# A change to a kernel

A Trainium2 kernel in raw Bass. Each change is traced through the code before it is run; then its result is given, and at the end why.

## The inputs

From the reference program:

~~~python
D_MODEL = 1024
BATCH = 1
SEQ = 512
DEPTH = 2
GRID_W = 64
CTX_LEN = 256
N_MOD = 9
D_FF = 2816
MACARON = 0.5
A_HEADS = 8
QK_NOPE = 64
QK_ROPE = 32
V_DIM = 64
Q_RANK = 384
KV_RANK = 256
A_WIDTH = A_HEADS * V_DIM
ATTN_SCALE = 1.0 / math.sqrt(QK_NOPE + QK_ROPE)
ROPE_BASE = 10000.0
Q_BLOCK = 128
CHUNK = 128
B_GROUPS = 4
B_GROUP_CH = 128
B_WIDTH = B_GROUPS * B_GROUP_CH
OFF_KV = Q_RANK
OFF_KR = Q_RANK + KV_RANK
OFF_B = OFF_KR + QK_ROPE
IN_E = OFF_B + 2 * B_WIDTH
CONV_W = 31
LN_EPS = 1e-5
RMS_EPS = 1e-6
ALPHA = (2 * DEPTH) ** 0.25
BETA = (8 * DEPTH) ** -0.25
N_EVEN = (DEPTH + 1) // 2
N_ODD = DEPTH // 2
_first_inputs = first_inputs
_narrow_inputs = first_inputs
DEPTH_2 = 1
GLA_HEADS = 4
GLA_DK = 128
GLA_DV = 128
GLA_RANK = 16
GLA_TAU = 16.0
GLA_CHUNK = 16
DIL_PATTERNS = ((128, 1), (512, 4), (2048, 16))
DIL_GROUPS = 3
DIL_HEADS = 4
DIL_DH = 128
DIL_BLOCK = 128
N_GROUPS = 4
EXPERTS_PER_GROUP = 8
N_EXPERTS = N_GROUPS * EXPERTS_PER_GROUP
TOP_K = 2
def setup_inputs(seed=0):
    out = dict(first_inputs(seed))
    for name, value in second_inputs(seed + 1).items():
        if name != "x":
            out[name + "_2"] = value
    return out
def setup_inputs(seed=0):
    import zlib
    import numpy as np
    out = dict(_drawn_inputs(seed))
    spreads = {}
    factors = {'gla_out_norm_g_2': 3.579,
     'dil_q_norm_g_2': 8.0,
     'dil_k_norm_g_2': 8.0,
     'b_branch_gate_2': 8.0,
     'b_router_group_2': 6.793,
     'b_router_expert_2': 6.36,
     'norm2_g_2': 2.827}
    for name, (base, spread) in spreads.items():
        noise = np.random.default_rng([zlib.crc32(name.encode()), seed]).standard_normal(out[name].shape)
        drawn = base * np.exp(spread * noise) if base else spread * noise
        out[name] = jnp.asarray(drawn.astype(out[name].dtype))
    for name, factor in factors.items():
        out[name] = (out[name] * factor).astype(out[name].dtype)
    return out
~~~

## The kernel

This version passes the check below. Parts that the changes do not touch are left out, as marked.

~~~python
import math
from contextlib import ExitStack
import concourse.bass as bass
from concourse import mybir
P = 128
ACT = mybir.ActivationFunctionType
ALU = mybir.AluOpType
AXX = mybir.AxisListType.X
F32 = mybir.dt.float32
F32R = mybir.dt.float32r
U32 = mybir.dt.uint32
I32 = mybir.dt.int32
D = 1024
KD = D // P
S = 512
# ... lines 16 to 35 left out
NCH = S // GC
# ... lines 37 to 42 left out
SLOTS = 4
SLOT = 2048
BLOCK = 32
# ... lines 46 to 54 left out
NCOL = _at
COL_TILES = -(-NCOL // P)
LOG_EXP = "natural_log_exp_and_others"
class Core:
    def sem(self, name):
        s = self.nc.alloc_semaphore(name)
        self.stage_sems.append(s)
        return s
# ... lines 63 to 67 left out
    def __init__(self, layer, first, count, conds, early=False):
        self.layer, self.first, self.count, self.conds, self.early = layer, first, count, conds, early
FIRST_MOD = 12
# ... lines 71 to 88 left out
class WeightRing:
    def __init__(self, ring, landed):
        self.ring, self.landed = ring, landed
        self.sections, self.total, self.issued, self.taken, self.entered = [], 0, 0, 0, 0
# ... lines 93 to 96 left out
    def _load(self, sp, n, i, r):
        base, per, _, _, source = self.sections[n]
        slot = (base + r) % SLOTS
        if not isinstance(i, int):
            sem, value = self.used[n](i, r - SLOTS) if r >= SLOTS else self.used[n](i - 1, r - SLOTS + per)
# ... lines 102 to 112 left out
        for n, (base, per, bodies, tail, _) in enumerate(self.sections):
# ... lines 114 to 134 left out
    def ahead(self, sp, *used):
        for fn in used:
            self.enter(fn)
        base, per, bodies, tail, _ = self.sections[self.entered - 1]
        self.issue(sp, base + per * bodies + tail + SLOTS)
    def take(self, eng):
        g = self.taken
        self.taken += 1
        eng.wait_ge(self.landed[g % SLOTS], 16 * (g // SLOTS + 1))
        return self.ring[:, g % SLOTS, :]
    def take_in_loop(self, eng, i, r, per=SLOTS):
        g = self.taken + r
        eng.wait_ge(self.landed[g % SLOTS], (16 * per // SLOTS) * i + 16 * (g // SLOTS + 1))
# ... lines 148 to 150 left out
    def landed_at(self, eng, g, i=0, per=0):
        eng.wait_ge(self.landed[g % SLOTS], (16 * per // SLOTS) * i + 16 * (g // SLOTS + 1))
# ... lines 153 to 161 left out
def sweep(w, cols=256):
# ... lines 163 to 174 left out
def plan_weights(k):
    a, w = k.a, k.weights
    def first_mod(view, i, r):
        rows = rows_of(a["w_mod"][0])
        if r < KD:
            return view[:, 0:2 * D].rearrange("p (k n) -> p k n", k=1), rows[:, r:r + 1, 0:2 * D]
        kk = 2 * (r - KD)
        return wide(view, D, 2), rows[:, kk:kk + 2, 2 * D:3 * D]
    w.plan(0, FIRST_MOD, first_mod, per=FIRST_MOD)
# ... lines 184 to 217 left out
    def pw(view, i, r):
        at = (1 - r % 2) * D + (r // 2) * 256 + i * 512
# ... lines 220 to 231 left out
    def merge(view, i, r):
        if r < 2:
            return wide(view), rows_of(a["w_branch_gate_2"][0])[:, :, span(i * 256 + D * r, 256)]
# ... lines 235 to 242 left out
def finish_modulation(dve, link, mod, cols, b_mod, first, last, conds):
    for w in range(conds):
        link(dve.tensor_tensor(mod[:, w, 8 * first:8 * last], cols[:, 8 * first:8 * last, w], b_mod[:, 8 * first:8 * last], ALU.add))
    for idx in range(first, last):
        x = mod[:, 0:conds, 8 * idx:8 * idx + 8]
        if idx in (1, 4, 7):
            link(dve.tensor_scalar(x, x, 1.0, None, ALU.add))
        if idx in (2, 8):
            link(dve.tensor_scalar(x, x, 0.5, None, ALU.mult))
def load_and_modulate(k, chosen, gate_rows):
    nc, a, W = k.nc, k.a, k.weights
    NT = T0 // P
# ... lines 255 to 278 stand in the diff
        @block.sync
        def _(sp):
            for name in FIRST:
                sp.dma_start(vec[COLUMN[name]:COLUMN[name] + KD, 0, :], k.flat[name]).then_inc(s_first, 16)
# ... lines 283 to 289 stand in the diff
            pool.memset(k.rms_eps[:], RMS_EPS).then_inc(s_clear, 1)
            pool.memset(vec[:, COL_TILES - 1, :], 0.0).then_inc(s_zero, 1)
            pool.wait_ge(s_zero, 1)
            n = 0
            for name, count in VECTORS:
                if name in FIRST:
                    continue
                done = 0
                while done < count:
                    row = COLUMN[name] + done
                    m = min(P - row % P, count - done)
                    pool.dma_start(vec[row % P:row % P + m, row // P, :], k.flat[name][done:done + m, :]).then_inc(s_vec, 16)
# ... lines 302 to 304 left out
            pool.wait_ge(s_con, 16)
            for i in range(0, P, BLOCK):
                pool.tensor_copy(k.fold[i:i + BLOCK, :], k.ident[i:i + BLOCK, i:i + BLOCK]).then_inc(s_fold, 1)
        @block.tensor
        def _(pe):
            def turn_vectors(c, at):
                return pe.transpose(half(6)[:, at:at + P], vec[:, c, :], k.ident[:])
            def turn_tokens(j):
                t, h = divmod(j, 2)
                if j % 4 == 0:
                    pe.wait_ge(s_x[j // 4], 16)
                if j >= 3:
                    pe.wait_ge((s_xa, s_xd)[(j - 3) % 2], (j - 3) // 2 + 1)
                for c in range(4):
# ... lines 319 to 338 stand in the diff
                    pe.wait_ge(s_vec, 16 * k.n_vec)
                    pe.wait_ge(s_silu, 1)
                    for c in range(4):
                        ins = turn_vectors(c, c * P)
                    ins.then_inc(s_vt, 1)
                if n == KD - 1:
                    pe.wait_ge(s_vc, 1)
# ... lines 346 to 425 stand in the diff
def unread(k):
    return k.PS[2][:, 7 * P:]
def split_product(pe, bank, w_hi, w_lo, x_hi, x_lo, halves, start, stop):
    passes = ((w_hi, x_hi), (w_hi, x_lo), (w_lo, x_hi))
    for n, (w, x) in enumerate(passes):
        for at, width in halves:
            ins = pe.matmul(bank[:, at:at + width], w, x[:, at:at + width],
                            start=start and n == 0, stop=stop and n == len(passes) - 1)
    return ins
class ColumnSums:
# ... lines 436 to 438 left out
    def dve(self, dve, acc, q, done):
# ... lines 440 to 442 left out
        for x in range(conds):
            dve.wait_ge(self.s_turn, done * conds + (x + 1))
            ins = dve.tensor_reduce(self.partial[:, x, span(2 * q, 2), :], self.spare[:, x, :].rearrange("p (h b c) -> p h b c", h=2, c=BLOCK),
                                    AXX, ALU.add)
            ins.then_inc(self.s_red, 1)
    def pe(self, pe, out, chunks, done):
        pe.wait_ge(self.s_red, chunks * self.conds)
        for b in range(P // BLOCK):
            ins = pe.matmul(out[b * BLOCK:(b + 1) * BLOCK], self.k.fold[:], self.partial[:, :, 0:2 * chunks, b], start=True, stop=True)
        ins.then_inc(done, 1)
def ffn_stage(k, name, l, s, idx, segments, extra=None, norm=None, gate=None):
    nc, W = k.nc, k.weights
# ... lines 455 to 458 left out
    assert per % SLOTS == 0 and FREST >= 4
    with ExitStack() as st:
        sb = lambda n, shape, dt: st.enter_context(nc.sbuf_tensor(f"{name}_{n}", shape, dt))
        h_hi, h_lo = sb("h_hi", [P, KD, T], F32R), sb("h_lo", [P, KD, T], F32R)
        f_hi, f_lo = sb("hidden_hi", [P, FG, T], F32R), sb("hidden_lo", [P, FG, T], F32R)
        w_hi, w_lo = sb("weights_hi", [P, 2, SLOT], F32R), sb("weights_lo", [P, 2, SLOT], F32R)
        tmp = sb("swiglu", [P, 2, T], F32)
        sem = lambda n: k.sem(f"{name}_{n}")
        s_hi, s_lo, s_mod, s_xhi, s_xlo, s_tile, s_silu, s_mul, s_fhi, s_flo, s_scaled, s_add = (
            sem("weights_hi"), sem("weights_lo"), sem("modulated"), sem("h_hi"), sem("h_lo"), sem("tiles"), sem("silu"), sem("product"),
            sem("hidden_hi"), sem("hidden_lo"), sem("scaled"), sem("added"))
        s_nrm, s_xn = sem("x_scaled"), sem("x_normed")
        s_acc, s_col, s_ch, s_sum = sem("modulation_sums"), sem("modulation_columns"), sem("chain"), sem("x_sum")
        s_gcol, s_gate = sem("gate_columns"), sem("gate_ready")
        A, conds = (extra.count, extra.conds) if extra else (0, 0)
        if extra:
            acc, turned = sb("modulation_acc", [P, conds, 256], F32), sb("modulation_turned", [P, conds, 256], F32)
            sums = ColumnSums(k, sem, sb("partial_sums", [P, conds, 2 * (FGS + 1) * A, P // BLOCK], F32), conds, turned)
        cols = k.PS[3][:, T0:T0 + 144].rearrange("p (m w) -> p m w", w=2)
# ... lines 478 to 481 left out
        def _(sp):
# ... lines 483 to 489 left out
            W.ahead(sp, lambda i, r: (s_lo, r + 1), used(0, FG), used(FGS, FREST))
# ... lines 491 to 497 left out
        def _(pe):
            def group(i, n):
                for c in range(n + 4):
                    pe.wait_ge(s_lo, i * CH + (c + 1))
# ... lines 502 to 505 left out
                    def free(b):
                        f = 2 * (c // 2) + b
                        m = 2 * (c - n) + b
                        if c >= n and m < 2:
                            pe.wait_ge(s_silu, i * FG + (n - 1 + b))
                        elif c >= n or (c % 2 == 0 and f < 2):
                            pe.wait_ge(s_add, i * KD + ((m if c >= n else f) - 1 + CREDIT))
                        elif c % 2 == 0:
                            pe.wait_ge(s_silu, i * FG + (f - 1))
# ... lines 515 to 519 left out
                    if c == 1 and gate:
                        pe.wait_ge(s_gate, 1)
# ... lines 522 to 528 left out
                                pe.wait_ge(s_flo, i * FG + (kk + 1))
                            for b in range(2):
                                ins = step(b, kk)
                                if kk == rows - 1:
                                    ins.then_inc(s_tile, 1)
                    else:
                        for b in range(2):
                            free(b)
                            for kk in range(rows):
                                ins = step(b, kk)
                            ins.then_inc(s_tile, 1)
# ... lines 540 to 546 stand in the diff
                group(i, FG)
            group(FGS, FREST)
            if extra:
                first = 2 * extra.first
                sums.pe(pe, cols[:, first:first + 2 * (FGS + 1) * A, :].rearrange("p m w -> p w m"), (FGS + 1) * A, s_col)
        @block.scalar
        def _(act):
            def chunk_hi(i, c, n):
                rows = KD if c < n or c >= CH else n
                raw = W.take_in_loop(act, i, 2 + group_loads(n, extra).index(("ffn", c)) if c > 1 or i else c, per)
                act.activation(w_hi[:, c % 2, 0:rows * 256], raw[:, 0:rows * 256], ACT.Copy).then_inc(s_hi, 1)
            def group(i, n, last=False):
                for c in range(n + 4):
                    if c < n:
                        for b in range(2):
                            f = 2 * (c // 2) + b
                            if c % 2 == 0:
# ... lines 564 to 566 left out
                                act.activation(tmp[:, b, :], G[b][:, 0:T], ACT.Silu).then_inc(s_silu, 1)
# ... lines 568 to 570 left out
                    if not last or c + 2 < n + 4:
                        act.wait_ge(s_tile, i * (2 * CH) + (2 * c + 2))
                        chunk_hi(i, c + 2, n)
            chunk_hi(0, 0, FG)
# ... lines 575 to 584 left out
            chunk_hi(0, 1, FG)
            with act.Fori(0, FGS) as i:
                group(i, FG)
            group(FGS, FREST, last=True)
        @block.vector
        def _(dve):
            def chunk_lo(i, c, n):
                rows = KD if c < n or c >= CH else n
                dve.wait_ge(s_hi, i * CH + (c + 1))
                raw = W.slot(2 + group_loads(n, extra).index(("ffn", c)) if c > 1 else c)
                dve.tensor_tensor(w_lo[:, c % 2, 0:rows * 256], raw[:, 0:rows * 256],
                                  w_hi[:, c % 2, 0:rows * 256].bitcast(F32), ALU.subtract).then_inc(s_lo, 1)
            def group(i, n, last=False):
                for c in range(n + 4):
                    for b in range(2):
# ... lines 600 to 609 left out
                        elif c % 2:
                            dve.wait_ge(s_silu, i * FG + (f + 1))
# ... lines 612 to 614 left out
                            dve.tensor_tensor(f_lo[:, f, :], tmp[:, b, :], f_hi[:, f, :].bitcast(F32), ALU.subtract).then_inc(s_flo, 1)
# ... lines 616 to 652 left out
            for kk in range(KD):
# ... lines 654 to 658 left out
                dve.tensor_tensor(h_lo[:, kk, :], tmp[:, kk % 2, :], h_hi[:, kk, :].bitcast(F32), ALU.subtract).then_inc(s_xlo, 1)
            n = [0]
            if gate:
                dve.wait_ge(s_gcol, 1)
                finish_modulation(dve, lambda ins: chained(dve, s_ch, n, ins), mod, cols, k.b_mod(l), idx + 2, idx + 3, conds)
                dve.sem_inc(s_gate, 1)
# ... lines 665 to 675 left out
class Ledger:
    def __init__(self, k):
        self.sem = {n: [k.sem(f"norm_{n}{u}") for u in range(2)] for n in STEPS}
        self.chain, self.cols, self.rescaled, self.kept = (k.sem(f"norm_{n}") for n in ("chain", "columns", "rescaled", "kept"))
        self.done = {n: 0 for n in STEPS}
        self.norms, self.n_kept, self.n = 0, 0, [0]
class Boundary:
    def __init__(self, k, st, name, ledger, columns, bufs, operand, keeps=True, **changed):
        sb = lambda n: st.enter_context(k.nc.sbuf_tensor(f"{name}_{n}", [P, KD], F32))
# ... lines 685 to 688 left out
        self.base = dict(ledger.done)
# ... lines 690 to 702 left out
    def wait_columns(self, eng):
        eng.wait_ge(self.ledger.cols, self.nth)
# ... lines 705 to 712 left out
    def half(self, u):
        return slice(HALF * u, HALF * u + HALF)
# ... lines 715 to 773 left out
        at = self.half(u)
# ... lines 775 to 800 left out
class Modulated(Boundary):
    def __init__(self, k, st, name, ledger, l, idx, ln, bufs, operand, bias=None):
        super().__init__(k, st, name, ledger, [k.col[:, COLUMN[n] + ln:COLUMN[n] + ln + KD] for n in ("ln_g", "ln_b")], bufs, operand)
        self.mod, self.idx, self.bias = k.mod[l], idx, bias
    def columns(self, dve):
        link = lambda ins: chained(dve, self.ledger.chain, self.ledger.n, ins)
# ... lines 807 to 816 left out
        dve.sem_inc(self.ledger.cols, 1)
class Activated(Boundary):
# ... lines 819 to 828 left out
        for kk in range(KD):
# ... lines 830 to 840 left out
    def columns(self, dve):
        dve.sem_inc(self.ledger.cols, 1)
# ... lines 843 to 854 left out
        at = self.half(u)
        self.inc(dve.tensor_tensor(self.h_lo[:, kk, at], self.z[:, kk % 4, :], self.h_hi[:, kk, at].bitcast(F32), ALU.subtract), "lo", u)
class Twice(Boundary):
# ... lines 858 to 860 left out
    def columns(self, dve):
        dve.sem_inc(self.ledger.cols, 1)
# ... lines 863 to 878 left out
        for kk in range(KD):
# ... lines 880 to 896 left out
        at = self.half(u)
# ... lines 898 to 901 left out
        for kk in range(KD):
# ... lines 903 to 907 left out
class Opening:
    def region(self, w, c):
        return w[:, SLOT * (c % 2):SLOT * (c % 2) + SLOT]
    def pe_head(self, pe, nb, during):
        k = self.k
        for u in range(2):
            for c in range(2):
                hi, lo = (wide(self.region(w, c)) for w in (self.w_hi, self.w_lo))
                at = nb.half(u)
                pe.wait_ge(self.s_lo, c + 1)
# ... lines 918 to 929 left out
class Ffn(Opening):
    def __init__(self, k, st, name, l, s, idx, extra, bufs, base, partial=None):
        self.k, self.idx, self.extra, self.base, self.mod = k, idx, extra, base, k.mod[l]
        self.h_hi, self.h_lo, self.f_hi, self.f_lo, self.w_hi, self.w_lo, self.tmp, self.acc = bufs
# ... lines 934 to 936 left out
        sem = lambda n: k.sem(f"{name}_{n}")
        (self.s_hi, self.s_lo, self.s_mod, self.s_xhi, self.s_xlo, self.s_tile, self.s_silu, self.s_mul, self.s_fhi, self.s_flo, self.s_scaled,
         self.s_add) = (sem("weights_hi"), sem("weights_lo"), sem("modulated"), sem("h_hi"), sem("h_lo"), sem("tiles"), sem("silu"),
                        sem("product"), sem("hidden_hi"), sem("hidden_lo"), sem("scaled"), sem("added"))
        self.s_nrm, self.s_xn, self.s_acc, self.s_col, self.s_ch, self.s_sum = (
            sem("x_scaled"), sem("x_normed"), sem("modulation_sums"), sem("modulation_columns"), sem("chain"), sem("x_sum"))
        self.n = [0]
        self.cols = k.PS[3][:, T0:T0 + 144].rearrange("p (m w) -> p m w", w=2)
# ... lines 945 to 969 left out
        first, chunks = 2 * self.extra.first, (FGS + 1) * self.A
        self.sums.pe(pe, self.cols[:, first:first + 2 * chunks, 0:1].rearrange("p m w -> p w m"), chunks, self.s_col)
    def pe_chunk(self, pe, i, n, c, x_ready=None):
        k = self.k
        G, U, Y = k.PS[0:2], k.PS[2:4], k.PS[0:2]
        pe.wait_ge(self.s_lo, i * CH + (c + 1))
        rows = KD if c < n else n
        hi, lo = (wide(self.region(w, c), 256, rows) for w in (self.w_hi, self.w_lo))
        x_hi, x_lo = (self.h_hi, self.h_lo) if c < n else (self.f_hi, self.f_lo)
        bank = (Y if c >= n else U if c % 2 else G)
        def free(b):
            f = 2 * (c // 2) + b
            m = 2 * (c - n) + b
            if c >= n and m < 2:
                pe.wait_ge(self.s_silu, i * FG + (n - 1 + b))
            elif c >= n or (c % 2 == 0 and f < 2):
                pe.wait_ge(self.s_add, i * KD + ((m if c >= n else f) - 1 + self.CREDIT))
            elif c % 2 == 0:
                pe.wait_ge(self.s_silu, i * FG + (f - 1))
# ... lines 989 to 1014 left out
    def pe_tail(self, pe, nb, during):
        pe.wait_ge(self.s_silu, FGS * FG + FREST)
# ... lines 1017 to 1034 left out
        rows = KD if c < n or c >= CH else n
        raw = self.raw(act, i, c, n)
        act.activation(self.region(self.w_hi, c)[:, 0:rows * 256], raw[:, 0:rows * 256], ACT.Copy).then_inc(self.s_hi, 1)
    def act_tail_hi(self, act, t):
        raw = self.raw(act, FGS, FREST + t, FREST)
# ... lines 1040 to 1054 left out
    def act_group(self, act, i, n, last=False, first=False, tail=False):
# ... lines 1056 to 1075 left out
        rows = KD if c < n or c >= CH else n
# ... lines 1077 to 1104 left out
        before = sum(extras_of(n, self.extra)[:c])
# ... lines 1106 to 1119 left out
    def dve_group(self, dve, i, n, last=False, first=False, tail=False, between=lambda c: None):
# ... lines 1121 to 1141 left out
        first = self.extra.first
# ... lines 1143 to 1148 left out
class Projection:
    def __init__(self, k, st, name, source, bufs, base):
        self.k, self.source, self.base = k, source, base
        self.x_hi, self.x_lo, self.w_hi, self.w_lo = bufs
        sem = lambda n: k.sem(f"{name}_{n}")
        self.s_xhi, self.s_xlo, self.s_hi, self.s_lo = sem("x_hi"), sem("x_lo"), sem("weights_hi"), sem("weights_lo")
        self.loads = 4
    PIECES = 2
# ... lines 1157 to 1161 left out
    def piece(self, view, x):
# ... lines 1163 to 1172 left out
        raw = self.k.weights.landed_at(act, self.base)
# ... lines 1174 to 1176 left out
        raw = self.k.weights.ring[:, self.base % SLOTS, :]
# ... lines 1178 to 1180 left out
        raw = self.k.weights.landed_at(act, self.base + c)
# ... lines 1182 to 1184 left out
        raw = self.k.weights.ring[:, (self.base + c) % SLOTS, :]
# ... lines 1186 to 1188 left out
        for kk in range(KD):
# ... lines 1190 to 1217 left out
class Convolution(Opening):
    def __init__(self, k, st, name, bufs, base, Y, out, tmp, shifted, taps, columns):
        self.k, self.base, self.Y, self.out, self.tmp = k, base, Y, out, tmp
        self.shifted, self.taps, self.columns = shifted, taps, columns
        self.h_hi, self.h_lo, self.w_hi, self.w_lo = bufs
        sem = lambda n: k.sem(f"{name}_{n}")
        self.s_hi, self.s_lo, self.s_tile, self.s_gate, self.s_value, self.s_edges = (
            sem("weights_hi"), sem("weights_lo"), sem("tiles"), sem("gates"), sem("values"), sem("edges"))
# ... lines 1226 to 1232 left out
        raw = self.k.weights.landed_at(act, self.base + c)
# ... lines 1234 to 1238 left out
        raw = self.k.weights.ring[:, (self.base + c) % SLOTS, :]
# ... lines 1240 to 1288 left out
        first = COLUMN["o_w_dw"]
# ... lines 1290 to 1345 left out
        for kk in range(0, 4):
# ... lines 1347 to 1350 left out
        for kk in range(4, 8):
# ... lines 1352 to 1355 left out
    def dve_taps(self, dve, q, during):
# ... lines 1357 to 1360 left out
        last = {}
# ... lines 1362 to 1400 left out
class Halves:
    ORDER = ((0, 1, 2, 3), (1, 2, 0, 3))
    def __init__(self, k, st, name, bufs, spare, base):
        self.k, self.base, self.spare = k, base, spare
        self.h_hi, self.h_lo, self.w_hi, self.w_lo = bufs
        sem = lambda n: k.sem(f"{name}_{n}")
        self.s_hi, self.s_lo = ([sem(f"{n}{c}") for c in range(4)] for n in ("weights_hi", "weights_lo"))
# ... lines 1408 to 1414 left out
        at = SLOT * (2, 0, 1)[c]
        return (self.w_hi, self.w_lo)[part][:, at:at + SLOT]
    def act_chunk(self, act, c):
        raw = self.k.weights.landed_at(act, self.base + c)
        act.activation(self.region(0, c), raw, ACT.Copy).then_inc(self.s_hi[c], 1)
    def chunk_lo(self, eng, c):
        eng.wait_ge(self.s_hi[c], 1)
        raw = self.k.weights.ring[:, (self.base + c) % SLOTS, :]
        eng.tensor_tensor(self.region(1, c), raw, self.region(0, c).bitcast(F32), ALU.subtract).then_inc(self.s_lo[c], 1)
# ... lines 1424 to 1451 left out
        self.k, self.base, self.out = k, base, out
        self.h_hi, self.h_lo, self.w_hi, self.w_lo = bufs
        sem = lambda n: k.sem(f"{name}_{n}")
        self.s_hi, self.s_lo, self.s_tile, self.s_out = sem("weights_hi"), sem("weights_lo"), sem("tiles"), sem("gates")
# ... lines 1456 to 1459 left out
        raw = self.k.weights.landed_at(act, self.base + c)
# ... lines 1461 to 1463 left out
        raw = self.k.weights.ring[:, (self.base + c) % SLOTS, :]
# ... lines 1465 to 1471 left out
    for kk in range(KD):
# ... lines 1473 to 1479 left out
    for kk in range(KD):
# ... lines 1481 to 1485 left out
    def __init__(self, nb, gate, order, bank, following, first=0, done=None, free=(4, 6), sums=(3, 4, 1), adds=None):
        self.nb, self.gate, self.order, self.bank, self.following, self.first = nb, gate, order, bank, following, first
# ... lines 1488 to 1507 left out
        for kk in range(KD):
# ... lines 1509 to 1515 left out
        for kk in range(KD):
# ... lines 1517 to 1520 left out
        for kk in range(KD):
# ... lines 1522 to 1525 left out
        for kk in range(KD):
            nb.act_square(act, 1, kk)
        nb.act_root(act, 1)
        for kk in range(KD):
# ... lines 1530 to 1580 left out
        for kk in range(KD):
# ... lines 1582 to 1585 left out
        for kk in range(KD):
# ... lines 1587 to 1590 left out
        for kk in range(KD):
# ... lines 1592 to 1594 left out
        for kk in range(KD):
            nb.act_square_again(act, 1, kk)
        nb.act_root(act, 1, 1)
        for kk in range(KD):
# ... lines 1599 to 1602 left out
        for kk in range(KD):
# ... lines 1604 to 1607 left out
        for kk in range(4):
# ... lines 1609 to 1617 left out
        for kk in range(KD):
# ... lines 1619 to 1623 left out
        self.nb, self.following, self.after, self.order = nb, following, after, [list(range(KD))] * 2
# ... lines 1625 to 1642 left out
        for kk in range(KD):
# ... lines 1644 to 1646 left out
        for kk in range(KD):
# ... lines 1648 to 1679 left out
def trunk(k, room, operand, gates):
    nc, W = k.nc, k.weights
    with ExitStack() as st:
# ... lines 1683 to 1729 left out
        last = base(Gates(k, st, "g_gates", in_bufs, at[-1], gates))
# ... lines 1731 to 1970 left out
class Parts:
# ... lines 1972 to 2030 left out
    def token_jobs(self, dve, act=lambda t: None):
# ... lines 2032 to 2040 left out
        def part(t):
# ... lines 2042 to 2053 left out
    PIECES = 2
    def wait_chunk(self, pe, s, chunk, kk):
        last = self.PIECES - 1
# ... lines 2057 to 2081 left out
def product_stage(k, name, jobs, used=(), pool=None, dve_first=None, dve_last=None, loads=(), pe_needs_loads=True, parts=None, later_loads=(), tail=None, ahead=0, behind=0):
# ... lines 2083 to 2089 left out
    with ExitStack() as st:
# ... lines 2091 to 2106 left out
        def chunk_hi(act, n):
            raw = k.weights.take(act)
            if n >= 2:
                act.wait_ge(s.out, last_of[n - 2] + 1)
            for at in parts.pieces(n):
                act.activation(parts.w_hi[:, n % 2, at], raw[:, at], ACT.Copy).then_inc(s.w_hi, 1)
        def chunk_lo(dve, n):
            raw = k.weights.ring[:, (base + n) % SLOTS, :]
            for x, at in enumerate(parts.pieces(n)):
                dve.wait_ge(s.w_hi, x + 1 if n == 0 else n + parts.PIECES)
                dve.tensor_tensor(parts.w_lo[:, n % 2, at], raw[:, at], parts.w_hi[:, n % 2, at].bitcast(F32), ALU.subtract).then_inc(s.w_lo, 1)
# ... lines 2118 to 2458 left out
def latent_attention(k, QT, KT, V, AB, P_hi, P_lo):
# ... lines 2460 to 2462 left out
    with ExitStack() as st:
# ... lines 2464 to 2467 left out
        s_sc, s_mx, s_nm, s_exp, s_ri, s_pa, s_pd, s_t, s_hi, s_lo, s_pv, s_low, s_o = (
# ... lines 2469 to 2635 left out
class Decays:
# ... lines 2637 to 2663 left out
    def of(self, x, h, g, u):
        part = x[:, h * NCH:(h + 1) * NCH].rearrange("p (n u c) -> p n u c", u=2, c=g)[:, :, u, :]
# ... lines 2666 to 3000 left out
def dilated_scores(k, dil, shared, OA):
# ... lines 3002 to 3007 left out
    with ExitStack() as st:
# ... lines 3009 to 3026 left out
        def _(pe):
# ... lines 3028 to 3038 left out
            def turn(n, c):
# ... lines 3040 to 3044 left out
                part = tiles[n % ST][4 * c:4 * c + 4]
# ... lines 3046 to 3175 left out
def mixture(k, MX, out):
    nc, a = k.nc, k.a
    k.rows_dram = nc.dram_tensor("normed_rows", (S, D), F32).ap()
    k.expert_out = nc.dram_tensor("expert_outputs", (2 * S, D), F32).ap()
# ... lines 3180 to 3211 left out
def project_and_route(k, MX, XR, HR, operands, gates, pairs, ids, tokens):
    nc, a, W = k.nc, k.a, k.weights
    gain = norm_columns(k, "norm2_g_2")
    LG = NG + EXPERTS
    with ExitStack() as st:
# ... lines 3217 to 3244 left out
        s_ld, s_lt, s_t, s_ca, s_lg, s_ch, s_act, s_rk, s_rows, s_iota, s_gn, s_slot, s_ids = (
# ... lines 3246 to 3255 left out
        PIECES = 2
# ... lines 3257 to 3336 left out
        def _(act):
            def chunk_hi(n):
                raw = W.take(act)
                if n >= 2:
                    act.wait_ge(s_out, 2 * n - 2)
                for at in pieces(n):
                    act.activation(w_hi[:, n % 2, at], raw[:, at], ACT.Copy).then_inc(s_whi, 1)
# ... lines 3344 to 3375 left out
        def _(dve):
            n = [0]
            link = lambda ins: chained(dve, s_ch, n, ins)
            def chunk_lo(n):
                for x, at in enumerate(pieces(n)):
                    dve.wait_ge(s_whi, n + PIECES if n else x + 1)
                    dve.tensor_tensor(w_lo[:, n % 2, at], W.ring[:, (base + n) % SLOTS, at], w_hi[:, n % 2, at].bitcast(F32),
                                      ALU.subtract).then_inc(s_wlo, 1)
# ... lines 3384 to 3456 left out
            dve.tensor_tensor(ge[:], ge[:], lt[:], ALU.subtract).then_inc(s_ch, 1)
# ... lines 3458 to 3490 left out
        def _(pool):
            pool.iota(lane[:], pattern=[[1, P]], base=0, channel_multiplier=0, allow_small_or_imprecise_dtypes=True).then_inc(s_iota, 1)
            pool.iota(idv[:], pattern=[[S, 2], [P, ST]], base=-EMPTY, channel_multiplier=1, allow_small_or_imprecise_dtypes=True).then_inc(s_iota, 1)
            pool.iota(starts[:], pattern=[[BLOCK, NB]], base=0, channel_multiplier=0, allow_small_or_imprecise_dtypes=True).then_inc(s_iota, 1)
            pool.iota(ends[:], pattern=[[BLOCK, NB]], base=BLOCK, channel_multiplier=0, allow_small_or_imprecise_dtypes=True).then_inc(s_iota, 1)
# ... lines 3496 to 3509 left out
def experts(k, XR, HR, last_rows, pairs, ids, tokens, gates, out):
    nc = k.nc
    raw, landed = k.raw, k.raw_landed
    with ExitStack() as st:
# ... lines 3514 to 3526 left out
        s_first, s_set, s_xt, s_xc, s_silu, s_he, s_ht, s_hc, s_ya, s_yb = (
            sem("first_half"), sem("set_done"), sem("x_turned"), sem("x_copied"), sem("silu"), sem("hidden"),
# ... lines 3529 to 3531 left out
        s_y = [sem(f"chosen{t}") for t in range(ST)]
        s_landed, s_gd, s_gate, s_clear, s_lane, s_token, s_hot = (
# ... lines 3534 to 3537 left out
        chosen = k.expert_out.rearrange("(c t p) d -> p c t d", c=2, p=P)
        taken = lambda t: k.weights.ring[:, t, :].rearrange("p (c d) -> p c d", c=2)
# ... lines 3540 to 3551 left out
        def _(sp):
            def phase_done(p, u, f):
                if f % 2:
                    sp.wait_ge(s_set, of(p, u, 9, 3 * (f // 2) + 3))
                else:
                    sp.wait_ge(s_first, of(p, u, 3, f // 2 + 1))
# ... lines 3558 to 3584 left out
            for t in range(ST):
                sp.dma_start(taken(t), chosen[:, :, t, :]).then_inc(s_y[t], 16)
# ... lines 3587 to 3591 left out
        def _(pool):
            def gather(p, u):
                pool.wait_ge(s_xt, of(p, u, 6, 6))
# ... lines 3595 to 3615 left out
            pool.tensor_copy(id_last[:], ids[:, span(of(n, 1, SETS, 0), SETS)]).then_inc(s_clear, 1)
            pool.memset(gate_last[:], 0.0).then_inc(s_clear, 1)
            pool.memset(YS[:], 0.0).then_inc(s_clear, 1)
            pool.iota(lanes, pattern=[[1, S]], base=0, channel_multiplier=0, allow_small_or_imprecise_dtypes=True).then_inc(s_lane, 1)
            pool.wait_ge(s_clear, 3)
# ... lines 3621 to 3625 left out
            for s in range(SETS):
                pool.sem_inc(s_go, 1)
                pool.indirect_dma_start(out=gate_last[:, s:s + 1], out_offset=None, in_=k.gates_dram,
                                        in_offset=bass.IndirectOffsetOnAxis(ap=id_last[:, s:s + 1], axis=0),
                                        bounds_check=2 * S - 1, oob_is_err=False).then_inc(s_gate, 16)
# ... lines 3631 to 3644 left out
        def _(act):
            act.sem_inc(s_ya, SETS)
            def silu(s, p, u):
                act.wait_ge(s_set, of(p, u, 9, s + 1))
                act.activation(by_block(HE(s)), by_row(G(s)), ACT.Silu).then_inc(s_silu, 1)
# ... lines 3650 to 3663 left out
            def unit(p, u, last=False):
# ... lines 3665 to 3674 left out
                act.wait_ge(s_gate, 16 * SETS)
# ... lines 3676 to 3692 left out
        def _(dve):
            dve.sem_inc(s_yb, SETS)
            def x_out(i, p, u):
                dve.wait_ge(s_xt, of(p, u, 6, i + 1))
                s, half = i % SETS, i // SETS
                dve.tensor_copy(XT[:, s, 4 * half:4 * half + 4, :].rearrange("p k c -> p (k c)"), C[(i + 1) % 2]).then_inc(s_xc, 1)
            def hidden(s, p, u):
                dve.wait_ge(s_silu, of(p, u, SETS, s + 1))
# ... lines 3701 to 3706 left out
            def rows_lo(s):
                for half in range(2):
                    at = slice(512 * half, 512 * half + 512)
                    dve.wait_ge(s_yhi, 2 * s + half + 1)
                    dve.scalar_tensor_tensor(y_lo(s)[:, at], Y(s)[:, at], gate_last[:, s:s + 1], y_hi(s)[:, at].bitcast(F32), ALU.mult,
                                             ALU.subtract).then_inc(s_ylo, 1)
            def add_chosen(t):
                dve.wait_ge(s_xra, 2 * t + 2)
                dve.wait_ge(s_y[t], 16)
                for c, done in ((0, s_1), (1, s_2)):
                    if c:
                        dve.wait_ge(s_1, t + 1)
                    dve.scalar_tensor_tensor(XR[:, t, :], taken(t)[:, c, :], gates[:, c, t:t + 1], XR[:, t, :], ALU.mult, ALU.add).then_inc(done, 1)
# ... lines 3720 to 3758 left out
        def _(pe):
            def turn_x(i, p, u):
# ... lines 3761 to 3764 left out
                ins.then_inc(s_xt, 1)
# ... lines 3766 to 3780 left out
            def phase(f, s, p, u):
# ... lines 3782 to 3796 left out
                elif s == SETS - 1:
                    ins.then_inc(s_first, 1)
# ... lines 3799 to 3864 left out
            unit(n, 1, last=True)
# ... lines 3866 to 3872 left out
def norm_columns(k, name, base=0):
    return lambda kk: k.col[:, COLUMN[name] + base + kk:COLUMN[name] + base + kk + 1]
def stop_here(k):
    with k.nc.Block() as block:
        @block.sync
        def _(sp):
            for s in range(SLOTS):
                sp.wait_ge(k.weights.landed[s], 16 * ((k.weights.issued - s + SLOTS - 1) // SLOTS))
def build(nc, a, out, stop=None):
# ... lines 3882 to 3894 left out
    with ExitStack() as st:
        sb = lambda n, shape, dt=F32: st.enter_context(nc.sbuf_tensor(n, shape, dt))
        k.ident, k.ones = sb("ident", [P, P]), sb("ones", [P, P])
        k.fold = sb("fold", [P, BLOCK])
        k.rms_eps = sb("rms_eps", [P, 1])
        k.col = sb("col", [P, COL_TILES * P])
        k.mod = [sb(f"mod{l}", [P, 2, 72]) for l in range(2)]
        k.b_mod = lambda l: k.col[:, COLUMN["b_mod"] + 72 * l:COLUMN["b_mod"] + 72 * l + 72]
        k.cond = sb("cond", [P, 2, KD])
        k.cond2 = sb("conv_bias", [P, KD])
        k.X = sb("X", [P, KD, T0])
        k.x_sum = sb("x_sum", [P, T0])
        ring = sb("weight_ring", [P, SLOTS, SLOT])
        k.PS = [st.enter_context(nc.psum_tensor(f"banks{i}", [P, 1024], F32)) for i in range(4)]
        landed = [st.enter_context(nc.semaphore(f"weights_landed{i}")) for i in range(SLOTS)]
        k.weights = WeightRing(ring, landed)
        plan_weights(k)
# ... lines 3912 to 3919 stand in the diff
            return stop_here(k)
        room = st.enter_context(nc.sbuf_tensor("room", [P, KD * (S + 2 * PAD)], F32))
        even_mixer(k, room)
        if stop == 4:
            return stop_here(k)
        k.renew_semaphores()
        second_block(k, room, out, stop)
def shape_constants():
    import numpy as np
    f = np.float32
# ... lines 3930 to 3945 left out
    for g, (dil, span) in enumerate(((1, 128), (4, 128), (16, 128))):
# ... lines 3947 to 3976 left out
~~~

## The check

Each version is built for the chip and then run in the instruction-level simulator with its race detector on. The run must end, and the outputs must be finite and agree with the reference within bounds. A version can fail by a data race, a semaphore race, a deadlock, NaN or inf, wrong values, a read of memory that it has not written, or a refusal by the build. The simulator fills memory that was never written with NaN and refuses most reads of bytes that still belong to an earlier tile.

## Change 1, to the kernel above

~~~diff
--- before.py
+++ after.py
@@ -255,24 +255,22 @@
     with ExitStack() as st:
         sb = lambda n, shape, dt=F32: st.enter_context(nc.sbuf_tensor(n, shape, dt))
         rows, vec = sb("token_rows", [P, NT, D]), sb("vector_rows", [P, COL_TILES, P])
-        w_hi, w_lo = sb("ada_w_hi", [P, 2, SLOT], F32R), sb("ada_w_lo", [P, 2, SLOT], F32R)
-        cond4 = sb("ada_cond", [P, KD, P], F32R)
-        mrows = sb("ada_rows", [P, 2 * D])
+        cond32 = sb("ada_cond", [P, KD, BLOCK])
+        mrows, lane_of = sb("ada_rows", [P, 512]), sb("ada_lane_of", [P, 4, 2])
         sem = lambda n: k.sem(f"ld_{n}")
         s_x = [sem(f"tokens{i}") for i in range(NT // 2)]
-        s_con, s_first, s_vec, s_zero, s_clear, s_vt, s_vc, s_silu, s_chi, s_clo = (
+        s_con, s_first, s_vec, s_zero, s_clear, s_vt, s_vc, s_silu, s_cond = (
             sem("consts"), sem("first_vectors"), sem("vectors"), sem("vector_zeros"), sem("cleared"), sem("vectors_turned"),
-            sem("vectors_copied"), sem("silu"), sem("cond_hi"), sem("cond_lo"))
-        s_hi, s_lo, s_done, s_xt, s_xa, s_xd, s_row, s_gate, s_cols, s_ch, s_pad, s_fold = (
-            sem("w_hi"), sem("w_lo"), sem("products"), sem("x_turned"), sem("x_copied_act"), sem("x_copied_dve"), sem("mod_rows"),
+            sem("vectors_copied"), sem("silu"), sem("cond"))
+        s_done, s_xt, s_xa, s_xd, s_row, s_gate, s_cols, s_ch, s_pad, s_fold = (
+            sem("products"), sem("x_turned"), sem("x_copied_act"), sem("x_copied_dve"), sem("mod_rows"),
             sem("gate_rows"), sem("mod_columns"), sem("chain"), sem("cond_padded"), sem("fold"))
         block = st.enter_context(nc.Block())
-        base = W.taken
         half = lambda r: k.PS[r // 2][:, 512 * (r % 2):512 * (r % 2) + 512]
+        SCALES, GATE = half(0), half(2)
         cols = half(6)[:, 0:144].rearrange("p (m w) -> p m w", w=2)
         turned = lambda j: half((4, 5, 7)[j % 3])
         FIRST = ("c", "c_ctx")
-        COLUMNS = {KD + 1: (0, 6), KD + 2: (6, 11), KD + 3: (11, 16)}
         def x_part(j):
             t, h = divmod(j, 2)
             return k.X[:, 4 * h:4 * h + 4, t * P:(t + 1) * P], turned(j).rearrange("p (a b) -> p a b", a=4)
@@ -283,7 +281,7 @@
             sp.dma_start(k.ident[:], a["k_ident"]).then_inc(s_con, 16)
             for i, src in enumerate((a["x"][0][0:2 * P], a["x"][0][2 * P:], a["ctx"][0])):
                 sp.dma_start(rows[:, 2 * i:2 * i + 2, :], src.rearrange("(t p) d -> p t d", p=P)).then_inc(s_x[i], 16)
-            W.ahead(sp, lambda i, r: (s_lo, 2 * r + 2))
+            W.ahead(sp, lambda i, r: (s_done, r + 1))
         @block.gpsimd
         def _(pool):
             pool.memset(k.ones[:], 1.0).then_inc(s_clear, 1)
@@ -319,20 +317,18 @@
                     ins = pe.transpose(turned(j)[:, c * P:(c + 1) * P], rows[:, t, (4 * h + c) * P:(4 * h + c + 1) * P], k.ident[:])
                 ins.then_inc(s_xt, 1)
             def product(n):
-                for piece in range(2):
-                    pe.wait_ge(s_lo, 2 * n + piece + 1)
-                    for part, w in enumerate((w_hi, w_lo)):
-                        for q in range(2 * piece, 2 * piece + 2):
-                            kk, r = (n, q) if n < KD else (2 * (n - KD) + q // 2, 4 + q % 2)
-                            ins = pe.matmul(half(r), cond4[:, kk, :], w[:, n % 2, 512 * q:512 * q + 512],
-                                            start=kk == 0 and part == 0, stop=kk == KD - 1 and part == 1)
-                    ins.then_inc(s_done, 1)
+                raw = W.take(pe)
+                for q in range(4):
+                    kk, out, first, last = (n, SCALES, 0, KD - 1) if n < KD else (2 * (n - KD) + q // 2, GATE, KD, FIRST_MOD - 1)
+                    ins = pe.matmul(out[BLOCK * q:BLOCK * (q + 1), :], cond32[:, kk, :], raw[:, 512 * q:512 * q + 512],
+                                    start=n == first, stop=n == last)
+                ins.then_inc(s_done, 1)
             pe.wait_ge(s_con, 16)
             pe.wait_ge(s_first, 32)
             pe.transpose(half(6)[:, 512 - 2 * KD:512], vec[0:2 * KD, 0, :], k.ident[0:2 * KD, 0:2 * KD]).then_inc(s_vt, 1)
             for j in range(2 * NT):
                 turn_tokens(j)
-            pe.wait_ge(s_clo, 1)
+            pe.wait_ge(s_cond, 1)
             for n in range(FIRST_MOD):
                 product(n)
                 if n == KD - 2:
@@ -346,80 +342,51 @@
                     for c in range(4, COL_TILES):
                         ins = turn_vectors(c, (c - 4) * P)
                     ins.then_inc(s_vt, 1)
-                if n == KD - 1:
-                    pe.wait_ge(s_xa, NT)
-                    pe.wait_ge(s_xd, NT)
-                if n == KD + 1:
-                    pe.wait_ge(s_row, 4)
+                if n == KD:
+                    pe.wait_ge(s_row, 1)
                     pe.wait_ge(s_vc, 2)
-                if n in COLUMNS:
-                    for m in range(*COLUMNS[n]):
-                        ins = pe.matmul(cols[:, m, :], mrows[0:34, m * P:(m + 1) * P], chosen[0:34, :], start=True, stop=True)
+                    for m in range(2 * KD):
+                        ins = pe.matmul(cols[:, m, :], mrows[:, m % 4 * P:(m % 4 + 1) * P], lane_of[:, m // 4, :], start=True, stop=True)
                     ins.then_inc(s_cols, 1)
             pe.wait_ge(s_clear, 2)
             pe.wait_ge(s_fold, P // BLOCK)
         @block.scalar
         def _(act):
-            def chunk_hi(n):
-                raw = W.take(act)
-                for at in (0, 1024):
-                    if n >= 2:
-                        act.wait_ge(s_done, 2 * n - 3 + at // 1024)
-                    act.activation(w_hi[:, n % 2, at:at + 1024], raw[:, at:at + 1024], ACT.Copy).then_inc(s_hi, 1)
             act.wait_ge(s_vt, 1)
             act.activation(k.cond[:], half(6)[:, 512 - 2 * KD:512].rearrange("p (w k) -> p w k", w=2), ACT.Silu).then_inc(s_silu, 1)
             act.wait_ge(s_silu, 1)
             act.wait_ge(s_pad, 1)
-            act.activation(cond4[:, :, 0:2], k.cond[:].rearrange("p w k -> p k w"), ACT.Copy).then_inc(s_chi, 1)
+            act.activation(cond32[:, :, 0:2], k.cond[:].rearrange("p w k -> p k w"), ACT.Copy).then_inc(s_cond, 1)
             for j in range(0, 2 * NT, 2):
                 act.wait_ge(s_xt, j + 1)
                 act.activation(*x_part(j), ACT.Copy).then_inc(s_xa, 1)
-            for n in range(FIRST_MOD):
-                chunk_hi(n)
-                if n == KD:
-                    act.wait_ge(s_done, 2 * KD)
-                    for r in (0, 2):
-                        act.activation(mrows[:, 512 * r:512 * r + 512], half(r), ACT.Copy).then_inc(s_row, 1)
-            act.wait_ge(s_done, 2 * FIRST_MOD)
-            act.activation(gate_rows[:, 0:512], half(4), ACT.Copy).then_inc(s_gate, 1)
+            act.wait_ge(s_done, FIRST_MOD)
+            act.activation(gate_rows[:], GATE, ACT.Copy).then_inc(s_gate, 1)
             act.wait_ge(s_gate, 1)
         @block.vector
         def _(dve):
             n = [0]
             link = lambda ins: chained(dve, s_ch, n, ins)
-            def chunk_lo(c):
-                for at in (0, 1024):
-                    dve.wait_ge(s_hi, 2 * c + 1 + at // 1024)
-                    piece = slice(at, at + 1024)
-                    dve.tensor_tensor(w_lo[:, c % 2, piece], W.ring[:, (base + c) % SLOTS, piece], w_hi[:, c % 2, piece].bitcast(F32),
-                                      ALU.subtract).then_inc(s_lo, 1)
-            dve.memset(chosen[:], 0.0)
-            link(dve.memset(mrows[:, 0:KD * P], 0.0))
-            dve.tensor_copy(cond4[:].rearrange("p k n -> p (k n)"), mrows[:, 0:KD * P]).then_inc(s_pad, 1)
+            dve.memset(cond32[:], 0.0).then_inc(s_pad, 1)
+            link(dve.memset(lane_of[:], 0.0))
             dve.wait_ge(s_con, 16)
-            dve.tensor_copy(chosen[0:2, :], k.ident[0:2, 0:2])
-            link(dve.tensor_copy(chosen[32:34, :], k.ident[32:34, 32:34]))
-            dve.wait_ge(s_chi, 1)
-            dve.tensor_tensor(cond4[:, :, 32:34], k.cond[:].rearrange("p w k -> p k w"), cond4[:, :, 0:2].bitcast(F32), ALU.subtract).then_inc(s_clo, 1)
+            for q in range(4):
+                at = slice(BLOCK * q, BLOCK * q + 2)
+                ins = dve.tensor_copy(lane_of[at, q, :], k.ident[at, BLOCK * q:BLOCK * q + 2])
+            link(ins)
+            link(dve.tensor_tensor(chosen[:], lane_of[:, 0:2, :], lane_of[:, 2:4, :], ALU.add))
             for j in range(1, 2 * NT, 2):
                 dve.wait_ge(s_xt, j + 1)
                 dve.tensor_copy(*x_part(j)).then_inc(s_xd, 1)
-            for c in range(FIRST_MOD):
-                chunk_lo(c)
-                if c == KD - 1:
-                    dve.wait_ge(s_vt, 2)
-                    dve.tensor_copy(k.col[:, 0:512], half(6)).then_inc(s_vc, 1)
-                if c == KD:
-                    dve.wait_ge(s_done, 2 * KD)
-                    for r in (1, 3):
-                        dve.tensor_copy(mrows[:, 512 * r:512 * r + 512], half(r)).then_inc(s_row, 1)
-                    dve.wait_ge(s_vt, 3)
-                    dve.tensor_copy(k.col[:, 512:COL_TILES * P], half(6)[:, 0:COL_TILES * P - 512]).then_inc(s_vc, 1)
-            dve.wait_ge(s_cols, len(COLUMNS))
+            dve.wait_ge(s_vt, 2)
+            dve.tensor_copy(k.col[:, 0:512], half(6)).then_inc(s_vc, 1)
+            dve.wait_ge(s_done, KD)
+            dve.tensor_copy(mrows[:], SCALES).then_inc(s_row, 1)
+            dve.wait_ge(s_vt, 3)
+            dve.tensor_copy(k.col[:, 512:COL_TILES * P], half(6)[:, 0:COL_TILES * P - 512]).then_inc(s_vc, 1)
+            dve.wait_ge(s_cols, 1)
             dve.wait_ge(s_vc, 2)
             finish_modulation(dve, link, k.mod[0], cols, k.b_mod(0), 0, 2, 2)
-            dve.wait_ge(s_done, 2 * FIRST_MOD)
-            link(dve.tensor_copy(gate_rows[:, 512:1024], half(5)))
 def idle_products(k, pe, bank, n):
     for _ in range(n):
         pe.matmul(bank[:, 0:P], k.ident[:], k.ones[:], start=True, stop=True)
@@ -540,7 +507,7 @@
             if gate:
                 chosen, rows = gate
                 for m in range(KD):
-                    ins = pe.matmul(cols[:, 8 * (idx + 2) + m, :], rows[0:34, m * P:(m + 1) * P], chosen[0:34, :], start=True, stop=True)
+                    ins = pe.matmul(cols[:, 8 * (idx + 2) + m, :], rows[:, m % 4 * P:(m % 4 + 1) * P], chosen[:, m // 4, :], start=True, stop=True)
                 ins.then_inc(s_gcol, 1)
             idle_products(k, pe, G[0], 6)
             with pe.Fori(0, FGS) as i:
@@ -3912,8 +3879,8 @@
         LAT = [(0, 0, S)]
         BOTH = [(0, 0, S), (1, S, C)]
         with ExitStack() as first:
-            chosen = first.enter_context(nc.sbuf_tensor("ada_chosen", [P, 2], F32))
-            gate_rows = first.enter_context(nc.sbuf_tensor("ada_gate_rows", [P, D], F32))
+            chosen = first.enter_context(nc.sbuf_tensor("ada_chosen", [P, 2, 2], F32))
+            gate_rows = first.enter_context(nc.sbuf_tensor("ada_gate_rows", [P, 512], F32))
             load_and_modulate(k, chosen, gate_rows)
             ffn_stage(k, "f00", 0, 0, 0, BOTH, MOD_IN_F00, gate=(chosen, gate_rows))
         if stop == 1:
~~~

### Trace

1. Hunks in order.
 - Allocations: `w_hi`, `w_lo` and `cond4` go. `cond32` [128, 8, 32], `mrows` [128, 512] and `lane_of` [128, 4, 2] come, all F32. Semaphores `s_hi`, `s_lo`, `s_chi`, `s_clo` go and `s_cond` comes. `SCALES` = `half(0)` (PS[0], first bank), `GATE` = `half(2)` (PS[1], first bank).
 - SP: ring release becomes `(s_done, r + 1)`.
 - PE `product`: takes the ring slot itself, makes four matmuls into four 32-partition quadrants, increments `s_done` once.
 - PE loop: the `s_xa`/`s_xd` waits go, `s_row` is waited to 1, and 16 column matmuls run once at n = 8.
 - ACT: no splitting; one `gate_rows` copy. DVE: builds `lane_of` and `chosen`, one `mrows` copy.
 - `ffn_stage`: gate matmuls contract all 128 partitions. `build`: `chosen` [128, 2, 2], `gate_rows` [128, 512].

2. Space and names. Every buffer shrinks, so no sum is needed. The removed names `base`, `COLUMNS`, `s_lo`, `s_clo` have their printed uses removed too. The left-out Pool lines 302 to 304 cannot be checked for them.

3. Ring release. `W.take(pe)` waits `landed[g % SLOTS]` for 16, 32, 48 on slot g % 4. Product 0 reads slot 0 and raises `s_done` to 1; the load reusing slot 0 (r = 4) needs use r − 4 = 0, so value 1. Middle: load 9 into slot 1 needs use 5, value 6, reached after product 5. Load 11 needs use 7, value 8. The four loads ahead need uses 8 to 11, values 9 to 12, and the final count is 12. The increment sits on q = 3 only. The Trainium skill's TensorEngine page says matmuls start and complete in program order, so the four reads are over. The release holds.

4. Are the new matmuls legal? Stationary `cond32[:, kk, :]` is [128, 32] F32, moving `raw[:, 512*q:512*q+512]` is F32 from the F32 ring, and output is 32 partitions × 512 fp32, exactly one bank. Output starts are 0, 32, 64, 96, each a column-tile position. Both operands start at partition 0 with 128 rows, so the row tile is the same for all four; the same-bank hazard belongs to different row tiles. No mixed dtype remains. Legal.

5. Accumulation flags. For n = 0 to 7: `first` = 0, `last` = 7, kk = n, output SCALES. At n = 0 all four quadrants get start. Does q = 1's start wipe q = 0? The skill's PSUM page puts the cleared zero region at the bank × the quadrants written, so the four groups are independent. For n = 8 to 11: kk = 2*(n−8) + q//2. At n = 8, q = 0, 1 take kk 0 and q = 2, 3 take kk 1, all with start; at n = 11, kk 6 and 7 with stop. Lane q in GATE sums even kk (q < 2) or odd kk (q ≥ 2), over columns 512*(q%2) onward. That matches `wide(view, D, 2)` with `rows[:, kk:kk + 2, 2*D:3*D]`. All eight rows of the contraction are covered once.

6. Who writes `cond32`? DVE `memset(cond32[:], 0.0).then_inc(s_pad, 1)`; ACT waits `s_pad` 1 and its own `s_silu` 1, then writes columns 0:2 in [p, k, w] order on both sides and raises `s_cond`; PE waits `s_cond` 1. The chain orders memset, ACT write and PE read. Columns 2 to 31 are zero, so lanes 2 to 31 of each quadrant come out 0, and every partition of both banks is written. No NaN multiplies a selector zero.

7. Selector. `lane_of` is memset under `link`, then four copies with `at` = 32q:32q+2 and `k.ident[at, 32q:32q+2]`, which give lane_of[32q+w, q, w] = 1. Starts at partitions 0, 32, 64, 96. `s_con` 16 covers `k.ident`. Only the last copy is linked; does the following add see the first three? The skill states the VectorE queue is strict FIFO, and a wait on the last copy's completion stands between. The stale-tail hazard it warns of concerns a consecutive pair with no semaphore; the pair here has one. Closed by `link(ins)`.
 `chosen` = lane_of[:, 0:2] + lane_of[:, 2:4]: both inputs start at partition 0, shapes [128, 2, 2]. chosen[:, 0] selects partitions 0, 1, 64, 65; chosen[:, 1] selects 32, 33, 96, 97. These are the two partial sums of each column half.

8. Column matmuls. For m = 0: mrows columns 0:128 with lane_of[:, 0]. For m = 6: columns 256:384, lane_of[:, 1], hence modulation columns 512 + 256 = 768 = 6*128. For m = 15: columns 384:512, lane 3, 1536 + 384 = 1920 = 15*128. Correct. In the FFN, m = 0..7 reads `rows[:, m%4*P...]` and `chosen[:, m//4, :]`: m = 5 gives 512 + 128 = 640. Correct.

9. Who orders `mrows` and `lane_of` before PE? PE at n = 8 waits `s_row` 1, raised by `tensor_copy(mrows[:], SCALES)`, which DVE issues after the linked selector writes. That copy waits `s_done` 8, so all of SCALES has stopped. Closed.

10. Bank `half(6)`. Conditioning transpose at columns 496:512, read by ACT before `s_silu` 1. At n = 6 PE waits `s_silu` and writes four vector tiles, `s_vt` = 2. DVE waits 2, copies, `s_vc` = 1. At n = 7 PE waits `s_vc` 1, writes the remaining tiles, `s_vt` = 3. DVE waits 3, copies, `s_vc` = 2. At n = 8 PE waits `s_vc` 2 before writing `cols`; DVE reads `cols` after `s_cols` 1. No two engines meet in the bank.

11. Removed `s_xa`/`s_xd` waits. They kept products out of `half(4)` and `half(5)`, which are `turned` banks. GATE is now `half(2)`, and `turned` uses 4, 5, 7, so nothing in the products touches them. Banks during products 9 to 11: PE writes PS[1] first bank, DVE reads `half(6)`; different banks. ACT reads GATE only after `s_done` 12. `half(1)` and `half(3)` have no readers in this function now.

12. Deadlock. PE's token turns need ACT and DVE x copies; ACT reaches them after `s_vt` 1 and `s_pad`, both early; DVE after `s_con`. After its copies DVE waits `s_vt` 2 (n = 6), then `s_done` 8 (product 7 precedes the n = 7 wait on `s_vc` 1, already given), then `s_vt` 3 (n = 7). PE at n = 8 waits on DVE items that need nothing later. ACT waits 12. `finish_modulation` needs `s_cols` 1, issued once. No cycle; every count matches.

13. Hand-over to the FFN. `gate_rows` is one ACT writer, waited by `s_gate` 1; `chosen` is linked on DVE; the last token copies precede waited instructions on their in-order queues. Full fp32 products replace the three-way split, so precision does not drop. The block's exit behaviour is not printed, though ACT and DVE have each waited on their own last write.

14. Weighing. No fault emerges. The riskiest access is PE reading ring slots directly while SP refills them, closed by `(s_done, r + 1)` against one increment per product; next is four start flags in one bank, closed by the quadrant rule. The forecast is a pass, with a small remainder for unseen lines.

Verdict before the run: it passes the check (chance of passing: 91 in 100).

### Result

The version passed the check.

## Why change 1 passed

A near version failed with a data race:

~~~text
PsumBankConflict: PSUM bank conflict (core 0): Activation READ(banks1) and the earlier DVE READ(banks1) both use PSUM bank 2, partitions 0-31, and nothing orders them: the earlier instruction is DVE instruction #20 and engine Activation is only synchronized with DVE instructions through #16.
Prior Instruction I-334 : DVE TensorCopy wait:S[ld_products]>=12 out=[dt.float32@ada_gate_rows_set+256:[[512, 128], [1, 256]]] in=[dt.float32@banks1_set+256:[[1024, 128], [1, 256]]]  update:S[ld_chain]++1
[cut]
~~~

From that version to this one:

~~~diff
--- before.py
+++ after.py
@@ -362,5 +362,5 @@
                 act.activation(*x_part(j), ACT.Copy).then_inc(s_xa, 1)
             act.wait_ge(s_done, FIRST_MOD)
-            act.activation(gate_rows[:, 0:256], GATE[:, 0:256], ACT.Copy).then_inc(s_gate, 1)
+            act.activation(gate_rows[:], GATE, ACT.Copy).then_inc(s_gate, 1)
             act.wait_ge(s_gate, 1)
         @block.vector
@@ -388,6 +388,4 @@
             dve.wait_ge(s_vc, 2)
             finish_modulation(dve, link, k.mod[0], cols, k.b_mod(0), 0, 2, 2)
-            dve.wait_ge(s_done, FIRST_MOD)
-            link(dve.tensor_copy(gate_rows[:, 256:512], GATE[:, 256:512]))
 def idle_products(k, pe, bank, n):
     for _ in range(n):
~~~

The place most easily broken is the evacuation of `GATE`. In this layout all four lanes of the gate product lie in one bank, `half(2)`, where the old code had two banks, `half(4)` read by ACT and `half(5)` read by DVE.

The near version kept the split between engines: ACT copied `GATE[:, 0:256]` and DVE copied `GATE[:, 256:512]`, each after `s_done` reached `FIRST_MOD`. Both waits order the readers after PE, and neither orders one reader after the other. The message names exactly this pair: the DVE TensorCopy waiting `S[ld_products]>=12` that reads `banks1` from column 256, and the Activation READ of `banks1`, both in PSUM bank 2, partitions 0-31, with "nothing orders them".

The rule is in the message and on the Trainium skill's PSUM page: two engines may not access one bank and quadrant at once, reads against reads included, even at disjoint columns.

In the passing version `act.activation(gate_rows[:], GATE, ACT.Copy).then_inc(s_gate, 1)` is the only read of `GATE` in this stage, after `act.wait_ge(s_done, FIRST_MOD)`. `SCALES` likewise has one reader, DVE's `mrows` copy. The four start flags in one bank are safe because the cleared region covers only the quadrants written.

On a chip. No chip run of this version is shown, and a pass in the simulator leaves that open.

The trace in hindsight. The forecast was right. Step 11, "ACT reads GATE only after `s_done` 12", with step 13, "one ACT writer", closes the place the near version broke, though neither step tests two readers of one bank as a hazard.

Step 2 is false: "Every buffer shrinks". `chosen` grows from [P, 2] to [P, 2, 2], 8 to 16 bytes per partition, and `lane_of` is new at 32 bytes; the total still falls far. Step 13's "three-way split" is also wrong: the removed code multiplied both parts of `cond4` (lanes 0 to 1 and 32 to 33) by both `w_hi` and `w_lo`, which makes four products. The conclusion that precision does not drop is not affected.

The closing "four start flags in one bank" is borne out in the simulator only. Steps 2 and 13 left open the unprinted Pool lines and the block's exit behaviour; the pass shows no fault there in this run.

To carry over. When a change packs results that lay in separate PSUM banks into one bank, check that the copies out are made by one engine or ordered between engines, since two reads at disjoint columns still conflict in a shared quadrant.
